# A change to a kernel

A Trainium2 kernel in Tile. Each change is traced through the code before it is run; then its result is given, and at the end why.

## The inputs

From the reference program:

~~~python
D_MODEL = 1024
BATCH = 1
SEQ = 2048
DEPTH = 1
HEAD_DIM = 64
A_Q_HEADS = 8
A_KV_HEADS = 2
A_GROUP = A_Q_HEADS // A_KV_HEADS
B_HEADS = 4
B_V_DIM = 2 * HEAD_DIM
A_Q = A_Q_HEADS * HEAD_DIM
A_KV = A_KV_HEADS * HEAD_DIM
B_QK = B_HEADS * 2 * HEAD_DIM
B_V = B_HEADS * B_V_DIM
MIX_WIDTH = A_Q + B_V
IN_WIDTH = A_Q + 2 * A_KV + 2 * B_QK + B_V
D_FF = 4 * D_MODEL
GRID_W = 64
ROPE_THETA = 10000.0
REL_BUCKETS = 32
REL_MAX_DIST = 128
Q_BLOCK = 128
EPS = 1e-6
kernel_name = "hymba_style_gqa_diffattn_encoder_layer"
_drawn_inputs = setup_inputs
def setup_inputs(seed: int = 0) -> dict:
    key = jax.random.key(seed)
    ks = jax.random.split(key, 20)
    f32 = jnp.float32
    nrm = lambda k, shape, s: jax.random.normal(k, shape, f32) * s
    return {
        "x": nrm(ks[0], (BATCH, SEQ, D_MODEL), 1.0),
        "attn_norm_g": 1.0 + nrm(ks[1], (DEPTH, D_MODEL), 0.05),
        "w_in": nrm(ks[2], (DEPTH, D_MODEL, IN_WIDTH), D_MODEL ** -0.5),
        "a_q_norm_g": 1.0 + nrm(ks[3], (DEPTH, HEAD_DIM), 0.05),
        "a_k_norm_g": 1.0 + nrm(ks[4], (DEPTH, HEAD_DIM), 0.05),
        "b_q_norm_g": 1.0 + nrm(ks[5], (DEPTH, HEAD_DIM), 0.05),
        "b_k_norm_g": 1.0 + nrm(ks[6], (DEPTH, HEAD_DIM), 0.05),
        "lambda_q1": nrm(ks[7], (DEPTH, HEAD_DIM), 0.1),
        "lambda_k1": nrm(ks[8], (DEPTH, HEAD_DIM), 0.1),
        "lambda_q2": nrm(ks[9], (DEPTH, HEAD_DIM), 0.1),
        "lambda_k2": nrm(ks[10], (DEPTH, HEAD_DIM), 0.1),
        "b_subln_g": 1.0 + nrm(ks[11], (DEPTH, B_V_DIM), 0.05),
        "rel_bias": nrm(ks[12], (REL_BUCKETS, B_HEADS), 0.5),
        "w_out": nrm(ks[13], (DEPTH, MIX_WIDTH, D_MODEL), MIX_WIDTH ** -0.5),
        "mlp_norm_g": 1.0 + nrm(ks[14], (DEPTH, D_MODEL), 0.05),
        "w_up": nrm(ks[15], (DEPTH, D_MODEL, D_FF), D_MODEL ** -0.5),
        "w_down": nrm(ks[16], (DEPTH, D_FF, D_MODEL), D_FF ** -0.5),
    }
def setup_inputs(seed=0):
    import zlib
    import numpy as np
    out = dict(_drawn_inputs(seed))
    spreads = {}
    factors = {'a_q_norm_g': 8.0,
     'a_k_norm_g': 8.0,
     'lambda_k1': 23.44,
     'lambda_q2': 31.866,
     'lambda_k2': 53.156,
     'lambda_q1': 8.0}
    for name, (base, spread) in spreads.items():
        noise = np.random.default_rng([zlib.crc32(name.encode()), seed]).standard_normal(out[name].shape)
        drawn = base * np.exp(spread * noise) if base else spread * noise
        out[name] = __import__('jax').numpy.asarray(drawn.astype(out[name].dtype))
    for name, factor in factors.items():
        out[name] = (out[name] * factor).astype(out[name].dtype)
    return out
~~~

## The kernel

This version passes the check below. Parts that the changes do not touch are left out, as marked.

~~~python
import math
from contextlib import ExitStack
import numpy as np
import concourse.bass as bass
import concourse.bacc as bacc
import concourse.tile as tile
from concourse import mybir
from concourse.bass_utils import run_bass_kernel_spmd
F32 = mybir.dt.float32
F32R = mybir.dt.float32r
AF = mybir.ActivationFunctionType
ALU = mybir.AluOpType
AX = mybir.AxisListType
PSUM = bass.MemoryType.PSUM
DRAM = bass.MemoryType.DRAM
P = 128
D = 1024
S = 2048
NT = S // P
ND = D // P
HD = 64
DFF = 4096
EPS = 1e-6
LAMBDA_INIT = 0.8 - 0.6 * math.exp(0.0)
BIGNEG = -3.0e38
GROUPS = ("A", "B0", "B1")
def w_in_columns(rows, group):
    if group == "A":
        return rows[:, 0:768]
    c0 = 0 if group == "B0" else 256
    return rows[:, 768:2304].rearrange("p (s c) -> p s c", s=3)[:, :, c0 : c0 + 256]
# ... lines 32 to 42 stand in the diff
    def pools(self, es, **fixed):
        return lambda n, b, **k: es.enter_context(self.tc.tile_pool(name=n, bufs=b, reuse_waits="tile", **fixed, **k))
    def constants(self, pool):
        nc, ap = self.nc, self.ap
        self.ident = pool.tile([P, P], F32, name="ident")
        self.dma(self.ident, ap["ident"])
        self.ones = pool.tile([P, 1], F32, name="ones")
        nc.vector.memset(self.ones, 1.0)
        self.mhalf = pool.tile([P, 16], F32, name="mhalf")
        nc.vector.memset(self.mhalf, -0.5)
        self.g_mix = pool.tile([P, 1], F32, name="g_mix")
        self.r_a = pool.tile([P, 8, NT], F32, name="r_a")
# ... lines 55 to 60 stand in the diff
        self.vb_d = pool.tile([2, S, 512], F32R, name="vb_d")
        self.va_d = pool.tile([S, P], F32, name="va_d")
        self.bias_d = pool.tile([4, 4096], F32, name="bias_d")
        self.bias_rep = pool.tile([4, P, 4096], F32, name="bias_rep")
        self.mix_d = pool.tile([D, S], F32, name="mix_d")
        self.hb_d = pool.tile([2, 4, P, 4, 512], F32, name="hb_d")
        self.ht_d = pool.tile([2, 4, P, 4, 512], F32, name="ht_d")
        self.wt_d = pool.tile([16, P, 512], F32, name="wt_d")
        self.us_d = pool.tile([7, 8, P, 16, P], F32, name="us_d")
        self.x1_d = pool.tile([S, D], F32, name="x1_d")
    def prologue(self, pool, wk, pst):
# ... lines 72 to 75 left out
        for i, n in enumerate(("lambda_q1", "lambda_k1", "lambda_q2", "lambda_k2")):
# ... lines 77 to 80 left out
        sm = pool.tile([P, 2], F32, name="sm")
        nc.vector.tensor_reduce(sm, pr, AX.X, ALU.add)
        ex = pool.tile([P, 2], F32, name="ex")
        nc.scalar.activation(ex, sm, AF.Exp)
        nc.vector.tensor_tensor(self.neglam, ex[:, 1:2], ex[:, 0:1], ALU.subtract)
        nc.vector.tensor_scalar(self.neglam, self.neglam, -LAMBDA_INIT, None, op0=ALU.add)
        top = pool.tile([P, 1], F32, name="top")
        nc.vector.tensor_reduce(top, sm, AX.X, ALU.max)
# ... lines 89 to 93 left out
        for i in range(8):
            cs = slice(i * 512, (i + 1) * 512)
            oh = wk([512], "onehot")
            self.dma(oh[0:32, :], ap["onehot"][:, cs])
            ps = pst.tile([P, 512], F32, name="pt")
            nc.tensor.matmul(ps[0:4, :], rb, oh[0:32, :], start=True, stop=True)
            fr = wk([512], "frow")
            nc.vector.tensor_copy(fr[0:4, :], ps[0:4, :])
            self.dma(self.bias_d[:, cs], fr[0:4, :])
            yield
        for h in range(4):
            for i in range(2):
                rows = slice(i * HD, (i + 1) * HD)
                self.dma(self.bias_rep[h, rows, :], self.bias_d[h : h + 1, :].broadcast_to([HD, 4096]))
                yield
    def rstd(self, pool, ss, n, scale, name):
        nc = self.nc
        ms = pool.tile([P, n], F32, name=name + "_ms")
        nc.vector.tensor_scalar(ms, ss, scale, EPS, op0=ALU.mult, op1=ALU.add)
# ... lines 113 to 128 left out
            pt = pst.tile([P, 4, P], F32, name="pt")
            for k in range(4):
                j = half * 4 + k
                nc.tensor.transpose(pt[:, k, :], xt[:, j * P : (j + 1) * P], self.ident)
            put(half, pt)
    def projections(self):
        nc, tc, ap = self.nc, self.tc, self.ap
# ... lines 136 to 141 stand in the diff
            psq = pool("psq", 2, space=PSUM)
            def wk(shape, name):
                t = wkp.tile([P, 640], F32, name=name, tag="wk")
                n = int(np.prod(shape))
                t = t[:, 0:n]
                return t.rearrange("p (a b) -> p a b", b=shape[1]) if len(shape) == 2 else t
            hs = {}
            def hidden(t):
                xt = xp.tile([P, D], F32, name="xt")
                self.dma(xt, ap["x"][0, t * P : (t + 1) * P, :])
                if t < NT - 1:
                    hi = hp.tile([P, ND, P], F32R, name="h_hi")
                    lo = hp.tile([P, ND, P], F32R, name="h_lo")
                else:
                    hi = xp.tile([P, ND, P], F32R, name="hx_hi", tag="xt")
                    lo = xp.tile([P, ND, P], F32R, name="hx_lo", tag="xt")
                sl = lambda a, half: a[:, half * 4 : half * 4 + 4, :]
                self.norm_transpose(xt, hi, sm, psh, "h", lambda half, pt: self.split(sl(hi, half), sl(lo, half), pt))
                hs[t] = hi, lo
            g_in = cst.tile([P, ND], F32, name="g_in")
            w = {}
            def weights(g, stage=None):
                w[g] = wp[g].tile([P, ND, 768], F32R, name="w_hi" + g), wp[g].tile([P, ND, 768], F32R, name="w_lo" + g)
                wh, wl = w[g]
                if stage:
                    raws = wp[GROUPS[-1]].tile([P, ND, 768], F32, name="w_raw" + g, tag=stage)
                for j in range(ND):
                    raw = raws[:, j, :] if stage else xp.tile([P, D], F32, name="xt")[:, 0:768]
                    src = w_in_columns(ap["w_in"][0, j * P : (j + 1) * P, :], g)
                    self.dma(raw if g == "A" else raw.rearrange("p (s c) -> p s c", s=3), src)
                    gj = g_in[:, j : j + 1]
                    nc.scalar.activation(wh[:, j, :], raw, AF.Copy, scale=gj)
                    nc.vector.scalar_tensor_tensor(wl[:, j, :], raw, gj, as32(wh[:, j, :]), op0=ALU.mult, op1=ALU.subtract)
                    if g == GROUPS[0] and j == ND // 2:
                        hidden(1)
            def gains():
# ... lines 178 to 180 left out
                for i, n in enumerate(("q", "k")):
# ... lines 182 to 190 left out
            def heads(t, g):
                ts = slice(t * P, (t + 1) * P)
# ... lines 193 to 197 left out
                for ps, c0, n in ((pq, 0, 512), (pv, 512, 256)):
                    for j in range(ND):
                        for k, (a, b) in enumerate(((hi, wh), (hi, wl), (lo, wh))):
                            nc.tensor.matmul(
                                ps, a[:, j, :], b[:, j, c0 : c0 + n],
                                start=(j == 0 and k == 0), stop=(j == ND - 1 and k == 2),
# ... lines 204 to 209 left out
                for ps, h0, h1 in parts:
                    nc.scalar.activation(sq[:, h0 * HD : h1 * HD], ps, AF.Square)
                ss = sm.tile([P, nh], F32, name="qss")
                nc.vector.tensor_reduce(ss, per_head(sq), AX.X, ALU.add)
                r = self.rstd(sm, ss, nh, 1.0 / HD, "qk")
                qn = wk([nh, HD], "qn")
                for ps, h0, h1 in parts:
                    rb = r[:, h0:h1].rearrange("p (h o) -> p h o", o=1).broadcast_to([P, h1 - h0, HD])
                    nc.vector.tensor_tensor(qn[:, h0:h1, :], per_head(ps), rb, ALU.mult)
                qo = wk([nh, HD], "qo")
                if isA:
                    va = sm.tile([P, P], F32, name="va")
                    nc.scalar.copy(va, pv[:, 128:256])
                    self.dma(self.va_d[ts, :], va)
                    cs = sm.tile([P, 2, HD], F32, name="cs")
                    self.dma(cs, ap["rope"][ts, :].rearrange("p (a d) -> p a d", a=2))
                    cg = sm.tile([P, 2, HD], F32, name="cg")
                    sg = sm.tile([P, 2, HD], F32, name="sg")
                    nc.gpsimd.tensor_tensor(cg, gq, cs[:, 0:1, :].broadcast_to([P, 2, HD]), ALU.mult)
                    nc.gpsimd.tensor_tensor(sg, gs, cs[:, 1:2, :].broadcast_to([P, 2, HD]), ALU.mult)
                    t2 = wk([nh, HD], "t2")
                    for i, (h0, h1) in enumerate(((0, 8), (8, 10))):
# ... lines 232 to 235 left out
                        for half in range(2):
                            b0 = half * 32
                            for part in range(2):
                                o0, i0 = b0 + part * 16, b0 + (1 - part) * 16
                                nc.vector.tensor_tensor(
                                    t2[:, h0:h1, o0 : o0 + 16], qn[:, h0:h1, i0 : i0 + 16],
                                    sg[:, i : i + 1, o0 : o0 + 16].broadcast_to([P, n, 16]), ALU.mult,
                                )
                    nc.vector.tensor_tensor(qo, qo, t2, ALU.add)
                else:
                    for i in range(2):
                        hsl = slice(4 * i, 4 * i + 4)
# ... lines 248 to 252 left out
                    for i in range(2):
                        self.dma(self.vb_d[i, ts, bi * 256 : bi * 256 + 256], vt[:, i, :])
                nb = nh // 2
                qf = qo.rearrange("p h d -> p (h d)")
                oh = op.tile([P, 5, P], F32R, name="oh")
                ol = op.tile([P, 5, P], F32R, name="ol")
                for b0 in range(0, nb, 4):
# ... lines 260 to 263 left out
                    self.split(oh[:, b0 : b0 + n, :], ol[:, b0 : b0 + n, :], pt[:, 0:n, :])
                spans = [(0, 0, 5)] if isA else [(0, 5 + 2 * bi, 2), (2, 9 + 2 * bi, 2)]
                for i, src in enumerate((oh, ol)):
                    for s0, d0, n in spans:
                        dst = self.qkT[i, d0 * P : (d0 + n) * P, ts].rearrange("(b p) t -> p b t", p=P)
                        self.dma(dst, src[:, s0 : s0 + n, :])
# ... lines 270 to 284 left out
            side = self.prologue(sm, wk, pst)
            for n, (t, g) in enumerate(items):
# ... lines 287 to 292 left out
    def attention(self):
        with ExitStack() as es:
            pool = self.pools(es)
            psc = pool("ps_sc", 3, space=PSUM)
            self.ps_score = lambda name: psc.tile([P, 512], F32, name=name, tag="score")
            self.ps_tb, self.ps_ob = pool("ps_tb", 1, space=PSUM), pool("ps_ob", 1, space=PSUM)
            self.ps_sa, self.ps_oa = pool("ps_sa", 2, space=PSUM), pool("ps_oa", 1, space=PSUM)
            self.attn, self.a_queries = [], []
# ... lines 301 to 307 stand in the diff
            step = lambda g: next(g, None)
            for n in range(16 * 32 + 40):
                for g, at in ((b_scores, 0), (a_maxima, 8)):
                    if n % 16 == at:
                        for _ in range(16):
                            step(g)
                if n % 2 == 0 and n >= 32:
# ... lines 315 to 317 left out
            for g in (a_values, b_values):
                for _ in g:
                    pass
    def b_scores(self, kp, tp, qp, sp, sm):
        nc = self.nc
        for h in range(4):
            src = self.bias_rep[h]
            T = {}
            K = [kp.tile([P, S], F32R, name="Kb") for _ in range(2)]
# ... lines 327 to 333 left out
            for qc in range(S // QB):
# ... lines 335 to 342 left out
                for qb in range(QB // P):
                    qg = qc * (QB // P) + qb
                    Pm, ls = [], []
                    for c in range(2):
                        Sm = sp.tile([P, S], F32, name="Sm")
                        mx = sm.tile([P, 4], F32, name="mx")
                        for kk in range(4):
                            ks = slice(kk * 512, kk * 512 + 512)
                            ps = self.ps_score("ps_s")
                            for i in range(2):
                                nc.tensor.matmul(
                                    ps, Q[:, c, i, qb * P : (qb + 1) * P], K[c][:, ks], start=(i == 0), stop=(i == 1)
# ... lines 355 to 357 left out
                            nc.vector.tensor_tensor_reduce(
                                out=Sm[:, ks], in0=ps, in1=T[t0][:, o - t0 : o - t0 + 512], scale=1.0, scalar=BIGNEG,
                                op0=ALU.add, op1=ALU.max, accum_out=mx[:, kk : kk + 1],
# ... lines 361 to 363 left out
                        negm = sm.tile([P, 1], F32, name="negm")
                        nc.vector.tensor_reduce(negm, mx, AX.X, ALU.max, negate=True)
                        if c == 0:
                            nc.vector.tensor_tensor(negm, negm, self.lns, ALU.add)
                        l = self.l_b[:, h, qg : qg + 1] if c == 0 else sm.tile([P, 1], F32, name="l1")
                        nc.scalar.activation(Sm, Sm, AF.Exp, bias=negm, accum_out=l)
                        Pm.append(Sm)
                        ls.append(l)
                        if c == 0:
                            yield
                    cf = sm.tile([P, 1], F32, name="cf")
# ... lines 375 to 377 left out
                    nc.gpsimd.tensor_tensor(Pm[0], Pm[0], Pm[1], ALU.add)
                    attn.append(Pm[0])
                    if qb == QB // P - 1:
                        self.attn.append((h, q0, attn))
                    yield
    def b_values(self, vp, ptp, op):
        nc = self.nc
        NQ = QB // P
        for h in range(4):
            V = [vp.tile([P, NT, P], F32R, name="Vb") for _ in range(2)]
            for i in range(2):
                self.dma(V[i], self.vb_d[i, :, h * P : (h + 1) * P].rearrange("(n p) e -> p n e", p=P))
            for qc in range(S // QB):
                hh, q0, attn = self.attn.pop(0)
                assert hh == h
                po = self.ps_ob.tile([P, QB], F32, name="po_b")
                for kp2 in range(NT // 2):
# ... lines 395 to 399 left out
                    th = ptp.tile([P, 2, QB], F32R, name="th")
                    tl = ptp.tile([P, 2, QB], F32R, name="tl")
                    self.split(th, tl, pt.rearrange("p k b q -> p k (b q)"))
                    for kk in range(2):
                        kb = kp2 * 2 + kk
                        for n, (a, b) in enumerate(((0, th), (1, th), (0, tl))):
                            nc.tensor.matmul(
                                po, V[a][:, kb, :], b[:, kk, :],
# ... lines 408 to 414 left out
    def a_maxima(self, kp, qp, sm):
        nc = self.nc
        NQ = QA // P
        for g in range(2):
# ... lines 419 to 425 left out
            for h0 in (g * 4, g * 4 + 2):
                for q0 in range(0, S, QA):
# ... lines 428 to 430 left out
                    for i, dst in ((0, Q[0:HD]), (0, Q[HD:P]), (1, Q1[0:HD])):
                        self.dma(dst, self.qkT[i, r0 : r0 + P, q0 : q0 + QA].rearrange("(c p) t -> p c t", c=2))
                    for i in range(2):
                        negms = sm.tile([P, NQ], F32, name="negma")
                        for qb in range(NQ):
                            mx = sm.tile([P, 4], F32, name="mxa")
                            for kk in range(4):
                                ps = self.ps_score("ps_m")
                                nc.tensor.matmul(
                                    ps, Q[:, i, qb * P : (qb + 1) * P], K[:, kk * 512 : kk * 512 + 512], start=True, stop=True
                                )
                                nc.vector.tensor_reduce(mx[:, kk : kk + 1], ps, AX.X, ALU.max)
                                if kk < 3:
                                    yield
                            nc.vector.tensor_reduce(negms[:, qb : qb + 1], mx, AX.X, ALU.max, negate=True)
# ... lines 446 to 453 left out
                        if i:
                            self.a_queries.append((g, h0, q0, K, K1, Q, Q1))
                        yield
    def a_values(self, pp, ap_, op, vp):
        nc = self.nc
        pending = None
        v_a = vp.tile([P, NT, P], F32, name="v_a")
        self.dma(v_a, self.va_d.rearrange("(n p) e -> p n e", p=P))
        for _ in range(4 * S // QA):
            g, h0, q0, K, K1, Q, Q1 = self.a_queries.pop(0)
            po = self.ps_oa.tile([P, QA], F32, name="po_a")
            acc = ap_.tile([P, 2, QA], F32, name="acc")
            prev = None
            for kb in range(NT):
                ks = slice(kb * P, (kb + 1) * P)
                pt = pp.tile([P, 2, QA], F32, name="pta")
                for i in range(2):
                    ps = self.ps_sa.tile([P, QA], F32, name="ps_a")
                    nc.tensor.matmul(ps, K[:, ks], Q[:, i, :], start=True, stop=False)
                    nc.tensor.matmul(ps, K1[:, ks], Q1[:, i, :], start=False, stop=True)
                    ex = nc.scalar.activation(pt[:, i, :], ps, AF.Exp)
                if kb:
                    nc.gpsimd.tensor_tensor(acc, prev if kb == 1 else acc, pt, ALU.add)
# ... lines 477 to 491 left out
                if kb == NT - 1:
                    pending = (acc, h0, q0)
# ... lines 494 to 498 left out
    def row_sums(self, acc, h0, q0):
        nc = self.nc
        NQ = QA // P
        for i in range(2):
            pl = self.ps_sa.tile([P, NQ, P], F32, name="ps_a")
            for qb in range(NQ):
                nc.tensor.transpose(pl[:, qb, :], acc[:, i, qb * P : (qb + 1) * P], self.ident)
            l = self.r_a[:, h0 + i, q0 // P : q0 // P + NQ]
            nc.vector.tensor_reduce(l, pl, AX.X, ALU.add)
        l = self.r_a[:, h0 : h0 + 2, q0 // P : q0 // P + NQ]
        nc.vector.reciprocal(l, l)
    def out_proj(self):
        nc, tc, ap = self.nc, self.tc, self.ap
        TC = 256
# ... lines 513 to 525 stand in the diff
            self.dma(gain, ap["mlp_norm_g"].rearrange("o (j p) -> p (o j)", p=P))
            for j in range(ND):
                raw = stage.tile([P, D], F32, name="wo_raw", tag="stage")
                self.dma(raw, ap["w_out"][0, j * P : (j + 1) * P, :])
                wh.append(wp[j].tile([P, D], F32R, name=f"wo_hi{j}"))
                wl.append(wp[j].tile([P, D], F32R, name=f"wo_lo{j}"))
                self.split(wh[j], wl[j], raw)
            rb = sm.tile([P, 4, NT], F32, name="rb_b", bufs=1)
            def subnorm(q):
                bs = slice(q * 4, q * 4 + 4)
                ps2 = pss.tile([P, 4, 4], F32, name="ps_ss")
                for h in range(4):
                    for c in range(2):
                        raw = mp.tile([P, TC], F32, name="m_raw")
                        t0 = q * 512 + c * TC
                        self.dma(raw, self.mix_d[(4 + h) * P : (5 + h) * P, t0 : t0 + TC])
                        sq = sm.tile([P, TC], F32, name="osq")
                        nc.scalar.activation(sq, raw, AF.Square)
# ... lines 544 to 548 left out
                lb = self.l_b[:, :, bs]
                v0, v1, wi = (sm.tile([P, 4, 4], F32, name=n) for n in ("ov0", "ov1", "owi"))
                nc.vector.scalar_tensor_tensor(v0, lb, EPS, lb, op0=ALU.mult, op1=ALU.mult)
                nc.vector.tensor_scalar(v0, v0, 1e-36, None, op0=ALU.max)
                nc.vector.scalar_tensor_tensor(v1, ps2, 1.0 / P, v0, op0=ALU.mult, op1=ALU.add)
                for h in range(4):
                    nc.gpsimd.tensor_tensor(rb[:, h, bs], v1[:, h, :], self.mhalf[:, 0:4], ALU.pow)
# ... lines 556 to 560 left out
                nc.vector.tensor_tensor(rb[:, :, bs], rb[:, :, bs], v1, ALU.mult)
            chunks = {}
            def prepare(tc_):
# ... lines 564 to 566 left out
                m2 = m2b if tc_ % 2 else m2a
                mh = m2.tile([P, ND, TC], F32R, name="m_hi")
                ml = m2.tile([P, ND, TC], F32R, name="m_lo")
                for j in range(ND):
                    raw = mp.tile([P, TC], F32, name="m_raw")
                    self.dma(raw, self.mix_d[j * P : (j + 1) * P, t0 : t0 + TC])
                    pr = psr.tile([P, NB, P], F32, name="pr")
                    prf = pr.rearrange("p a b -> p (a b)")
                    bs = slice(tc_ * NB, (tc_ + 1) * NB)
                    if j < 4:
                        re = sm.tile([P, NB, 2 * HD], F32, name="re")
                        src = self.r_a[:, 2 * j : 2 * j + 2, bs].rearrange("p h (b o) -> p h b o", o=1)
# ... lines 579 to 581 left out
                        nc.vector.tensor_tensor(raw, raw, prf, ALU.mult)
                    else:
# ... lines 584 to 586 left out
                        nc.vector.scalar_tensor_tensor(raw, raw, self.g_mix, prf, op0=ALU.mult, op1=ALU.mult)
                    self.split(mh[:, j, :], ml[:, j, :], raw)
                chunks[tc_] = mh, ml
            def block(tc_, b, before=None):
                mh, ml = chunks[tc_]
                r0 = tc_ * TC + b * P
                rows = slice(r0, r0 + P)
                xt = xp.tile([P, D], F32, name="xo")
                self.dma(xt, ap["x"][0, rows, :])
                for dh in range(2):
                    cs = slice(dh * 512, dh * 512 + 512)
                    py = psy.tile([P, 512], F32, name="py")
                    for j in range(ND):
                        for k, (a, w) in enumerate(((mh, wh), (mh, wl), (ml, wh))):
                            nc.tensor.matmul(
                                py, a[:, j, b * P : (b + 1) * P], w[j][:, cs],
                                start=(j == 0 and k == 0), stop=(j == ND - 1 and k == 2),
                            )
                    nc.vector.tensor_tensor(xt[:, cs], py, xt[:, cs], ALU.add)
# ... lines 606 to 608 left out
                hf = hp.tile([P, ND, P], F32, name="h2_f")
# ... lines 610 to 613 left out
                nc.scalar.activation(flat, xt, AF.Copy, scale=r)
                def put(half, pt):
                    sl = slice(half * 4, half * 4 + 4)
                    g = gain[:, sl].rearrange("p (j o) -> p j o", o=1).broadcast_to([P, 4, P])
                    nc.vector.tensor_tensor(hf[:, sl, :], pt, g, ALU.mult)
                self.transposes(flat, pst, put)
                c, th, s_ = r0 // 1024, (r0 // 512) % 2, (r0 // P) % 4
# ... lines 621 to 631 stand in the diff
            subnorm(1)
            prepare(0)
            for tc_ in range(8):
                if tc_ < 7:
                    prepare(tc_ + 1)
                else:
                    self.mlp_begin(early)
                if tc_ == 4:
                    self.up_load(0)
                    self.up_load(1)
                    self.B[0] = {n: self.operand(0, n) for n in self.RIGHT[:3]}
# ... lines 643 to 649 left out
    RIGHT = ("B11", "B21", "T2", "T3", "T1", "B22", "T4")
    NF = DFF // 256
    def right_sums(self, b11, b12, b21, b22, new, done):
        g = self.nc.gpsimd
        t = [new() for _ in range(3)]
        g.tensor_tensor(t[0], b12, b11, ALU.subtract)
        done(0, t[0])
        g.tensor_tensor(t[1], b22, t[0], ALU.subtract)
        done(1, t[1])
        g.tensor_tensor(t[2], b22, b12, ALU.subtract)
        done(2, t[2])
        t.append(new())
        g.tensor_tensor(t[3], b21, t[1], ALU.subtract)
# ... lines 663 to 672 stand in the diff
            self.in_place(t)
        return t
    def in_place(self, t):
        self.split(t[:, 0], t[:, 1], as32(t[:, 1]))
    ROUND = [(e, i) for lo, hi in ((0, 3), (3, 7)) for e in range(2) for i in range(lo, hi)]
    def item(self, s):
        d, r = divmod(s, 14)
        e, i = self.ROUND[r]
# ... lines 681 to 687 stand in the diff
        if n >= 2 * self.NF:
            return
        g = self.nc.gpsimd
# ... lines 691 to 697 stand in the diff
            self.ops[n] = {"A11": a11, "A12": a12, "A22": a22, "S1": x, "S2": y}
        else:
            g.tensor_tensor(x, a11, a21, ALU.subtract)
# ... lines 701 to 709 stand in the diff
            t = self.small_slot().rearrange("p h (j f) -> p h j f", f=P)
            self.split(t[:, 0], t[:, 1], self.ops[n][self.LEFT[i]])
            self.W[s] = t
    BANK = "YXYYZVY"
    def up_product(self, s):
        n, i = self.item(s)
# ... lines 716 to 723 stand in the diff
            for k, (wk, h) in enumerate(((0, 0), (0, 1), (1, 0))):
                self.nc.tensor.matmul(
                    ps, w[:, wk, j, :], b[:, h, j, :], skip_group_check=not start,
                    start=(start and j == 0 and k == 0), stop=(j == 3 and k == 2),
# ... lines 728 to 735 stand in the diff
    def mlp_first(self):
        for s in self.EARLY:
            self.up_product(s)
    def mlp_up(self, es):
# ... lines 740 to 749 stand in the diff
        todo = {}
# ... lines 751 to 757 stand in the diff
            return t
        def act(t, src):
            nc.scalar.activation(t, src, AF.Relu)
            nc.scalar.activation(t, t, AF.Square)
            return t
# ... lines 763 to 769 stand in the diff
            return t
        def after(s):
            n, i = self.item(s)
            x = val.setdefault(n, {})
            ps = self.PS[n, self.BANK[i]]
            if i in (0, 2, 3):
# ... lines 776 to 802 stand in the diff
            self.B[0][n] = self.operand(0, n, both=False)
        splits = {2: "T3", 4: "T1", 5: "B22", 6: "T4"}
        for s in range(7, 9):
            self.up_split(s)
        d = 14
        done = 14 * (self.NF - 1)
        for s in range(last + 1):
# ... lines 810 to 820 left out
            if r == 0:
                self.up_sums(n0 + 1, 1)
            elif r == 1:
                self.up_load(n0 + 2)
            elif r == 5:
                self.up_load(n0 + 3)
                self.up_sums(n0 + 2, 0)
# ... lines 828 to 833 stand in the diff
                self.B.setdefault(1, {})[name] = t
                later(s + 5, lambda t=t: self.in_place(t))
            if done <= s < last:
                self.down_early(r)
            for f in todo.pop(s, ()):
                f()
        for k in range(10, 16):
# ... lines 841 to 844 left out
    ORDER = ("B11", "B21", "B22", "T2", "T3", "T1", "T4")
    TERMS = {"B11": ("11",), "B21": ("21",), "B22": ("22",), "T2": ("00",), "T3": ("22", "12"), "T1": ("12", "11"), "T4": ("21", "00")}
    def w_down(self, blk, k, n=1):
        if blk == "00":
            return self.wt_d[k : k + n].rearrange("k p d -> p k d")
        fh, dh = int(blk[0]) - 1, int(blk[1]) - 1
        src = self.ap["w_down"][0].rearrange("(k h p) d -> h p k d", h=2, p=P)
        return src[fh, :, k : k + n, dh * 512 : dh * 512 + 512]
    def quad(self, i, k):
# ... lines 854 to 868 stand in the diff
    def fill_piece(self, i, k):
# ... lines 870 to 876 stand in the diff
        self.split(w[:, 0], w[:, 1], self.pending.pop((i, k)))
    STEPS = [(i, b) for i in range(7) for b in range(8)]
# ... lines 879 to 885 stand in the diff
        if m < len(self.STEPS):
            self.in_place(self.U[m])
    def down_early(self, r):
        if r in (3, 4, 5):
            self.u_load(r - 3)
        if r in (2, 6, 10):
            self.prepare_early({2: 0, 6: 4, 10: 8}[r])
        if r in (6, 8):
            self.u_split(r // 2 - 3)
        for k in {7: (0, 1), 8: (2,), 9: (3,), 10: (4,), 11: (5,), 12: (6,), 13: (7, 8, 9)}.get(r, ()):
            self.fill_piece(0, k)
        if r == 13:
            self.prepare_early(12)
    def mlp_down(self):
        nc, ap = self.nc, self.ap
        H = 512
        NK = DFF // 256
# ... lines 903 to 909 stand in the diff
            y12 = [keep.tile([P, H], F32, name=f"y12_{b}") for b in range(8)]
            def rows(half, b):
                t0 = (b // 4) * 1024 + half * 512 + (b % 4) * P
                return slice(t0, t0 + P)
            def plus(t, a, b, e=nc.vector):
                e.tensor_tensor(t, a, b, ALU.add)
            goes = {"B21": (0, 0), "B22": (0, 1), "T1": (1, 1), "T4": (1, 0)}
            def x1(i, b):
                n = self.ORDER[i]
# ... lines 919 to 925 stand in the diff
                return t
            def finish(i, b, ps, t):
                n = self.ORDER[i]
                store = lambda half, dh, t: (lambda: self.dma(out[0, rows(half, b), dh * H : dh * H + H], t))
                if n == "B11":
                    nc.scalar.copy(U[b], ps)
                elif n == "B22":
                    plus(y12[b], ps, t)
                elif n in ("T2", "T3"):
                    plus(U[b], ps, U[b])
                    if n == "T2":
                        plus(y12[b], y12[b], U[b], nc.gpsimd)
                else:
                    plus(t, ps, t)
                    if n == "T1":
                        plus(y12[b], ps, y12[b])
                        return [store(1, 1, t), store(0, 1, y12[b])]
# ... lines 943 to 949 stand in the diff
                nc.gpsimd.tensor_tensor(a, a, b, ALU.subtract)
                nc.gpsimd.tensor_tensor(a, c, a, ALU.subtract)
                return lambda: self.dma(self.wt_d[k], a)
            behind = []
            for m, (i, b) in enumerate(self.STEPS):
                x = x1(i, b)
                if m:
                    self.u_load(m + 2)
                if m < 16:
                    behind.append(t2(m))
# ... lines 960 to 966 stand in the diff
                if i < 6:
                    for k in range(6, 16) if b == 7 else (b - 1,) if b else ():
                        self.fill_piece(i + 1, k)
                ps = psd.tile([P, H], F32, name="pd")
                u = self.U.pop(m)
                for k in range(NK):
                    w = self.D.pop((i, k)) if b == 7 else self.D[i, k]
                    for q, (h, g) in enumerate(((0, 0), (0, 1), (1, 0))):
                        nc.tensor.matmul(
                            ps, u[:, h, k, :], w[:, g, :], start=(k == 0 and q == 0), stop=(k == NK - 1 and q == 2)
                        )
                for f in behind:
                    f()
                behind = finish(i, b, ps, x)
            for f in behind:
                f()
    def build(self):
        tc = self.tc
        with tc.tile_pool(name="const", bufs=1) as const, tc.tile_pool(name="dram", bufs=1, space=DRAM) as dram:
            self.constants(const)
            self.dram(dram)
# ... lines 988 to 997 stand in the diff
                self.mlp_down()
def _rope_table():
    rows = np.repeat(np.arange(S // 64), 64).astype(np.float32)
    cols = np.tile(np.arange(64), S // 64).astype(np.float32)
    half = HD // 2
    inv = (np.float32(1.0) / (np.float32(10000.0) ** (np.arange(0, half, 2, dtype=np.float32) / np.float32(half)))).astype(np.float32)
    ar, ac = (rows[:, None] * inv[None, :]).astype(np.float64), (cols[:, None] * inv[None, :]).astype(np.float64)
# ... lines 1005 to 1007 left out
def _onehot():
    rel = np.arange(4096) - 2047
    n = np.abs(rel)
    large = 8 + sum((n >= e).astype(np.int64) for e in (12, 16, 23, 32, 46, 64, 91))
# ... lines 1012 to 1017 left out
def kernel(**inputs):
# ... lines 1019 to 1021 left out
    given["ident"] = np.eye(P, dtype=np.float32)
    given["rope"] = _rope_table()
    given["onehot"] = _onehot()
    for name, v in given.items():
        a = np.ascontiguousarray(v)
        arrays[f"in_{name}"] = a
        ap[name] = nc.dram_tensor(f"in_{name}", a.shape, mybir.dt.from_np(a.dtype), kind="ExternalInput").ap()
    ap["out"] = nc.dram_tensor("out_y", (1, S, D), F32, kind="ExternalOutput").ap()
# ... lines 1030 to 1033 left out
~~~

## The check

Each version is built for the chip and then run in the instruction-level simulator with its race detector on. The run must end, and the outputs must be finite and agree with the reference within bounds. A version can fail by a data race, a semaphore race, a deadlock, NaN or inf, wrong values, a read of memory that it has not written, or a refusal by the build. The simulator fills memory that was never written with NaN and refuses most reads of bytes that still belong to an earlier tile. Tile gives a tile its slot at its first write; tiles of one tag take their slots in the order in which the code first writes them, while other ready work may be reordered; a deadlock over slots is found when the kernel is built.

## Change 1, to the kernel above

~~~diff
--- before.py
+++ after.py
@@ -32,11 +32,34 @@
 QA, QB = 512, 256
 def as32(ap):
     return ap.bitcast(F32)
+class Ring:
+    def __init__(self, pool, name, n):
+        self.name, self.places, self.order, self.users = name, [], [], {}
+        self.extend(pool, n)
+    def extend(self, pool, n):
+        k = len(self.places)
+        self.places += [pool(f"{self.name}{q}", 1) for q in range(k, k + n)]
+        self.order += range(k, k + n)
+    def take(self, shape, dtype, name, kept=False):
+        q = self.order.pop(0)
+        t = self.places[q].tile(shape, dtype, name=name, tag=self.name)
+        if kept:
+            self.users[id(t)] = [t, q, 1]
+        else:
+            self.order.append(q)
+        return t
+    def hold(self, t):
+        self.users[id(t)][2] += 1
+    def free(self, t):
+        u = self.users[id(t)]
+        u[2] -= 1
+        if not u[2]:
+            del self.users[id(t)]
+            self.order.append(u[1])
 class Builder:
     def __init__(self, nc, tc, ap):
         self.nc, self.tc, self.ap = nc, tc, ap
         self.raw, self.ops, self.W, self.PS, self.B, self.U, self.D, self.pending = ({} for _ in range(8))
-        self.slots = 0
     def dma(self, out, in_):
         fix = lambda a: as32(a) if a.dtype == F32R else a
         return self.nc.sync.dma_start(fix(out), fix(in_))
@@ -55,6 +78,7 @@
         self.l_b = pool.tile([P, 4, NT], F32, name="l_b")
         self.neglam = pool.tile([P, 1], F32, name="neglam")
         self.gain = pool.tile([P, ND], F32, name="g_mlp")
+        pool.tile([P, 96], F32, name="const_pad")
         self.lns = pool.tile([P, 1], F32, name="lns")
     def dram(self, pool):
         self.qkT = pool.tile([2, 13 * P, S], F32R, name="qkT_d")
@@ -136,6 +160,7 @@
         with ExitStack() as es:
             pool = self.pools(es)
             cst, xp, hp, wkp, op, sm = pool("swc", 1), pool("sx", 3), pool("sh", 2), pool("swk", 6), pool("so", 2), pool("ssm", 2)
+            pool("spad", 1).tile([P, 48], F32, name="s_pad")
             wp = {g: pool("w" + g, 1) for g in GROUPS}
             psh = pool("psh", 2, space=PSUM)
             pst = pool("pst", 2, space=PSUM)
@@ -301,7 +326,8 @@
             values_a = pool("ap", 3), pool("aa", 2), pool("ao", 1), pool("av", 1)
             values_b = pool("bv", 3), pool("bp", 2), pool("bo", 2)
             maxima_a = pool("ak", 1), pool("aq", 2)
-            scores_b = pool("bk", 3), pool("bt", 1), pool("bq", 2), pool("bs", 6), pool("bsm", 4)
+            bs = pool("bs", 6)
+            scores_b = pool("bk", 3), pool("bt", 1), pool("bq", 2), bs, pool("bsm", 4)
             maxima_a += (pool("asm", 4),)
             b_scores, b_values = self.b_scores(*scores_b), self.b_values(*values_b)
             a_maxima, a_values = self.a_maxima(*maxima_a), self.a_values(*values_a)
@@ -513,13 +539,13 @@
         NB = TC // P
         with ExitStack() as es:
             pool = self.pools(es)
-            m2b, xp, hp, hsp, stage = pool("om_b", 1), pool("ox", 2), pool("oh", 1), pool("ohs", 3), pool("ows", 1)
-            wp = [pool(f"ow{j}", 1) for j in range(ND)]
+            m2b, xp, hp, stage = pool("om_b", 1), pool("ox", 2), pool("oh", 2), pool("ows", 1)
+            wp = {j: pool(f"ow{j}", 1) for j in reversed(range(ND))}
             small = pool("osx", 2)
             psy, pst = pool("psy", 2, space=PSUM), pool("psto", 3, space=PSUM)
             early = ExitStack()
             pool = self.pools(early)
-            mp, sm, m2a = pool("om", 6), pool("osm", 2), pool("om_a", 1)
+            m2a, mp, sm = pool("om_a", 1), pool("om", 6), pool("osm", 2)
             pss, psr = pool("psss", 1, space=PSUM), pool("psr", 2, space=PSUM)
             wh, wl = [], []
             gain = self.gain
@@ -621,11 +647,11 @@
                 ts = slice(s_ * P, s_ * P + P)
                 for dh in range(2):
                     self.dma(self.hb_d[c, 2 * dh + th, :, :, ts], hf[:, dh * 4 : dh * 4 + 4, :])
-                if th:
+                if th and not c:
                     old = stage.tile([P, 2, 4, P], F32, name="h_old", tag="stage")
                     for dh in range(2):
                         self.dma(old[:, dh], self.hb_d[c, 2 * dh, :, :, ts])
-                    new = lambda: hsp.tile([P, 4, P], F32, name="h_sum")
+                    new = lambda: self.sums.take([P, 4, P], F32, "h_sum")
                     done = lambda i, t: self.dma(self.ht_d[c, i, :, :, ts], t)
                     self.right_sums(old[:, 0], hf[:, 0:4], old[:, 1], hf[:, 4:8], new, done)
             subnorm(0)
@@ -663,10 +689,7 @@
         done(3, t[3])
     PLACE = {"B11": 0, "B12": 1, "B21": 2, "B22": 3, "T1": 0, "T2": 1, "T3": 2, "T4": 3}
     def operand(self, c, n, both=True):
-        if n in self.RIGHT[:3]:
-            t = self.first.tile([P, 2, 4, 512], F32R, name=f"hop_{n}", tag="big")
-        else:
-            t = self.big.tile([P, 2, 4, 512], F32R, name=f"hop_{n}", tag="big")
+        t = (self.first if n in self.RIGHT[:3] else self.big).take([P, 2, 4, 512], F32R, f"hop_{n}")
         src = (self.hb_d if n[0] == "B" else self.ht_d)[c, self.PLACE[n]]
         self.dma(t[:, 1], src)
         if both:
@@ -681,7 +704,7 @@
         return 2 * d + e, i
     def up_load(self, n):
         if n < 2 * self.NF:
-            self.raw[n] = self.raws.tile([P, ND, 256], F32, name="wu_raw", tag="raw")
+            self.raw[n] = self.raws.take([P, ND, 256], F32, "wu_raw")
             f = n % self.NF
             self.dma(self.raw[n], self.ap["w_up"][0, :, f * 256 : f * 256 + 256].rearrange("(j p) f -> p j f", p=P))
     def up_sums(self, n, part):
@@ -691,7 +714,7 @@
         a11, a12, a21, a22 = (
             self.raw[n][:, k * 4 : k * 4 + 4, i * P : i * P + P] for i in range(2) for k in range(2)
         )
-        x, y = (self.sums.tile([P, 4, P], F32, name="w_sum", tag="sum") for _ in range(2))
+        x, y = (self.sums.take([P, 4, P], F32, "w_sum") for _ in range(2))
         if part == 0:
             g.tensor_tensor(x, a21, a22, ALU.add)
             g.tensor_tensor(y, x, a11, ALU.subtract)
@@ -701,9 +724,7 @@
             g.tensor_tensor(y, a12, self.ops[n]["S2"], ALU.subtract)
             self.ops[n].update(S3=x, S4=y)
     def small_slot(self):
-        pool = self.wop[0] if self.slots % 9 < 7 else self.wop[1]
-        self.slots += 1
-        return pool.tile([P, 2, 512], F32R, name="w_op", tag="op")
+        return self.wop.take([P, 2, 512], F32R, "w_op")
     def up_split(self, s):
         if s < 14 * self.NF:
             n, i = self.item(s)
@@ -716,8 +737,7 @@
         kind = self.BANK[i]
         start = i in (0, 1, 4, 5)
         if start:
-            pool = self.acc[0] if (n % 2, kind) in ((0, "Y"), (0, "X"), (1, "Y")) else self.acc[1]
-            self.PS[n, kind] = pool.tile([P, 512], F32, name="ps" + kind, tag="acc")
+            self.PS[n, kind] = self.acc[n % 2, kind].tile([P, 512], F32, name="ps" + kind, tag="acc")
         ps = self.PS[n, kind]
         w, b = self.W.pop(s), self.B[n // self.NF][self.RIGHT[i]]
         for j in range(4):
@@ -728,8 +748,8 @@
                 )
     def mlp_begin(self, early):
         early.close()
-        self.wop = [self.right("uw", 7)]
-        self.acc = [self.right("psua", 3, space=PSUM)]
+        self.wop = Ring(self.right, "uw", 7)
+        self.acc = {k: self.right(f"psu{k[1]}{k[0]}", 1, space=PSUM) for k in ((0, "Y"), (0, "X"), (1, "Y"))}
         for s in range(7):
             self.up_split(s)
     EARLY = (0, 1, 3)
@@ -740,10 +760,11 @@
         nc = self.nc
         H = 512
         pool = self.pools(es)
-        vp = pool("uv", 15)
-        self.wop.append(self.right("uw2", 2))
-        self.big = self.right("uh", 4)
-        self.acc.append(pool("psub", 5, space=PSUM))
+        vp = Ring(pool, "uv", 15)
+        self.wop.extend(self.right, 2)
+        self.big = Ring(self.right, "uh", 4)
+        for k in ((1, "X"), (0, "Z"), (0, "V"), (1, "Z"), (1, "V")):
+            self.acc[k] = pool(f"psu{k[1]}{k[0]}", 1, space=PSUM)
         es.enter_context(self.tc.manual_schedule())
         val = {}
         last = 14 * self.NF - 1
@@ -751,7 +772,7 @@
         def later(s, f):
             todo.setdefault(s, []).append(f)
         def v(name):
-            return vp.tile([P, H], F32, name=name, tag="v")
+            return vp.take([P, H], F32, name, kept=True)
         def add(name, a, b):
             t = v(name)
             nc.vector.tensor_tensor(t, a, b, ALU.add)
@@ -763,7 +784,10 @@
         def store(s, n, name, t):
             c, f = divmod(n, self.NF)
             dst = self.us_d[self.LEFT.index(name), c * 4 : c * 4 + 4, :, f, :].rearrange("b p t -> p b t")
-            later(s, lambda: self.dma(dst, t.rearrange("p (b t) -> p b t", t=P)))
+            def f():
+                self.dma(dst, t.rearrange("p (b t) -> p b t", t=P))
+                vp.free(t)
+            later(s, f)
         def sub(a, b, op=ALU.subtract):
             t = v("us")
             nc.gpsimd.tensor_tensor(t, a, b, op)
@@ -776,27 +800,59 @@
                 x[i] = v("uy")
                 nc.scalar.copy(x[i], ps)
             elif i == 1:
-                t = add("c11", ps, x.pop(0))
+                t = add("c11", ps, x[0])
+                vp.free(x.pop(0))
                 x["a11"] = act(t, t)
+                vp.hold(t)
                 store(s + 2, n, "A11", t)
             elif i == 4:
-                t = add("c22", ps, x.pop(3))
-                x["z"] = add("z", ps, x.pop(2))
+                t = add("c22", ps, x[3])
+                vp.free(x.pop(3))
+                x["z"] = add("z", ps, x[2])
+                vp.free(x.pop(2))
                 x["a22"] = act(t, t)
+                vp.hold(t)
                 store(s + 2, n, "A22", t)
             elif i == 5:
-                a21 = add("c12", ps, x.pop("z"))
+                a21 = add("c12", ps, x["z"])
+                vp.free(x.pop("z"))
                 act(a21, a21)
                 s1 = sub(a21, x["a22"], ALU.add)
                 s3 = sub(x["a11"], a21)
                 x["s2"] = sub(s1, x["a11"])
+                vp.hold(x["s2"])
+                for t in (a21, x["a11"], x["a22"]):
+                    vp.free(t)
                 for name, t in (("S1", s1), ("S3", s3), ("S2", x["s2"])):
                     store(s + 4, n, name, t)
             else:
                 a12 = act(v("c21"), ps)
+                vp.hold(a12)
                 store(s + 2, n, "A12", a12)
                 store(s + 5, n, "S4", sub(a12, x["s2"]))
+                vp.free(a12)
+                vp.free(x["s2"])
                 del val[n]
+        def late_sums(s, s_):
+            ts = slice(s_ * P, s_ * P + P)
+            b = [vp.take([P, 4, P], F32, "h_old", kept=True) for _ in range(4)]
+            for i, t in enumerate(b):
+                self.dma(t, self.hb_d[1, i, :, :, ts])
+            def f():
+                t = []
+                def new():
+                    t.append(vp.take([P, 4, P], F32, "h_sum", kept=True))
+                    return t[-1]
+                self.right_sums(*b, new, lambda i, t: None)
+                def g():
+                    for i in range(4):
+                        self.dma(self.ht_d[1, i, :, :, ts], t[i])
+                    for x in t:
+                        vp.free(x)
+                later(s + 6, g)
+                for x in b:
+                    vp.free(x)
+            later(s + 3, f)
         for s in self.EARLY:
             after(s)
         for n in self.RIGHT[3:]:
@@ -828,6 +884,8 @@
                 self.up_sums(n0 + 2, 1)
             elif r == 8:
                 self.up_sums(n0 + 3, 0)
+            if r == 5 and 1 <= s // d <= 4:
+                late_sums(s, s // d - 1)
             if n == self.NF - 1:
                 name = self.RIGHT[i]
                 t = self.operand(1, name, both=False)
@@ -854,15 +912,15 @@
         return (16 * i + k) % 24 >= 8
     def prepare_piece(self, i, k):
         terms = self.TERMS[self.ORDER[i]]
-        a = self.da.tile([P, 512], F32, name="wd_a")
+        a = self.da.take([P, 512], F32, "wd_a")
         self.dma(a, self.w_down(terms[0], k)[:, 0])
         if len(terms) > 1:
-            b = self.db.tile([P, 512], F32, name="wd_b")
+            b = self.db.take([P, 512], F32, "wd_b")
             self.dma(b, self.w_down(terms[1], k)[:, 0])
             self.nc.gpsimd.tensor_tensor(a, a, b, ALU.subtract)
         self.pending[i, k] = a
     def prepare_early(self, k):
-        t = self.raws.tile([P, 4, 512], F32, name="wd_raw", tag="raw")
+        t = self.raws.take([P, 4, 512], F32, "wd_raw")
         self.dma(t, self.w_down(self.TERMS[self.ORDER[0]][0], k, 4))
         for q in range(4):
             self.pending[0, k + q] = t[:, q, :]
@@ -870,7 +928,7 @@
         if not self.quad(i, k):
             self.D[i, k] = self.small_slot()
         elif k % 4 == 0:
-            t = self.big.tile([P, 2, 4, 512], F32R, name="wd_q", tag="big")
+            t = self.big.take([P, 2, 4, 512], F32R, "wd_q")
             for q in range(4):
                 self.D[i, k + q] = t[:, :, q, :]
         w = self.D[i, k]
@@ -879,7 +937,7 @@
     def u_load(self, m):
         if m < len(self.STEPS):
             i, b = self.STEPS[m]
-            t = self.first.tile([P, 2, 4, 512], F32R, name="u_op", tag="big")
+            t = self.first.take([P, 2, 4, 512], F32R, "u_op")
             self.U[m] = t.rearrange("p h a (k t) -> p h (a k) t", t=P)
             self.dma(self.U[m][:, 1], self.us_d[self.RIGHT.index(self.ORDER[i]), b])
     def u_split(self, m):
@@ -903,7 +961,7 @@
         out = ap["out"]
         with ExitStack() as es:
             pool = self.pools(es)
-            self.da, self.db, keep, xp = pool("dra", 7), pool("drb", 2), pool("dk", 1), pool("dx", 4)
+            self.da, self.db, keep, xp = Ring(pool, "dra", 7), Ring(pool, "drb", 2), pool("dk", 1), Ring(pool, "dx", 4)
             psd = pool("psd", 4, space=PSUM)
             es.enter_context(self.tc.manual_schedule())
             U = [keep.tile([P, H], F32, name=f"U{b}") for b in range(8)]
@@ -919,7 +977,7 @@
                 if n not in goes:
                     return None
                 half, dh = goes[n]
-                t = xp.tile([P, H], F32, name="x1")
+                t = xp.take([P, H], F32, "x1")
                 self.dma(t, self.x1_d[rows(half, b), dh * H : dh * H + H])
                 if n != "B22":
                     plus(t, t, U[b], nc.gpsimd)
@@ -943,7 +1001,7 @@
                     return [store(*goes[n], t)]
                 return []
             def t2(k):
-                a, b, c = self.da.tile([P, H], F32, name="wd_a"), *(self.db.tile([P, H], F32, name="wd_b") for _ in range(2))
+                a, b, c = self.da.take([P, H], F32, "wd_a"), *(self.db.take([P, H], F32, "wd_b") for _ in range(2))
                 self.dma(a, self.w_down("12", k)[:, 0])
                 self.dma(b, self.w_down("11", k)[:, 0])
                 self.dma(c, self.w_down("22", k)[:, 0])
@@ -960,7 +1018,8 @@
                 if i < 6:
                     for k in (6, 7) if b == 6 else (b,) if b < 6 else ():
                         self.prepare_piece(i + 1, k)
-                    for k in {5: (8, 9, 10), 6: (11, 12), 7: (13, 14, 15)}.get(b, ()):
+                    sums = len(self.TERMS[self.ORDER[i + 1]]) > 1
+                    for k in ({5: (8, 9, 10), 6: (11, 12), 7: (13, 14, 15)} if sums else {7: range(8, 16)}).get(b, ()):
                         self.prepare_piece(i + 1, k)
                 if m:
                     self.u_split(m + 1)
@@ -988,10 +1047,10 @@
             self.projections()
             self.attention()
             with ExitStack() as keep, ExitStack() as es:
-                self.first = self.pools(keep)("uf", 3)
+                self.first = Ring(self.pools(keep), "uf", 3)
                 self.right = self.pools(keep, side="right")
                 pool = self.pools(es)
-                self.raws, self.sums = pool("uraw", 2), pool("usum", 6)
+                self.raws, self.sums = Ring(pool, "uraw", 2), Ring(pool, "usum", 6)
                 self.out_proj()
                 self.mlp_up(es)
                 es.close()
~~~

### Trace

1. The hunks in order.
- `Ring` is added: each place is its own one-buffer pool. `take` pops the front place and, unless `kept`, appends it at once.
- `const_pad` (384 B) and `s_pad` (192 B) are added; `bs` is opened first in attention.
- `out_proj`: `hsp` goes, `oh` has 2 buffers, and `ow*` and `om_a` are reordered. Sums for c=1 are skipped there.
- `first`, `big`, `raws`, `sums` and `wop` become rings, and `acc` becomes one pool per bank.
- `mlp_up`: `vp` is a ring of 15 with counted frees; `late_sums` makes the c=1 sums.
- `mlp_down`: `da` (7), `db` (2) and `xp` (4) are rings. For single-term operands, pieces 8 to 15 are all prepared at b=7.

2. Pads and space. Growth is 384 B, 192 B, and one extra `h2_f` (4 KiB) against three removed `h_sum` tiles (6 KiB). The pads are never read. PSUM bank counts stay 3 + 5.

3. Does `late_sums` compute the same sums? The old call took B11 = `hb_d[c,0]`, B12 from `hf[:,0:4]` (dh=0, th=1, index 1), B21 index 2 and B22 index 3. The new `b` is `hb_d[1,0..3]` in that order, and `g` writes `ht_d[1, i]` for i 0..3. Its last write is at step 14·4+5+6 = 67, and the `ht_d[1]` operands are read only once n = NF-1 = 15, from step 98 on. The order is right.

4. Can `vp` run out (`order.pop(0)` on an empty list)? Take one round, with `after(s)` at step s.
- The previous round's last store (S4) is at r=13+5, which is r=4 of the next, so it is gone by r=5.
- At the end of r=5: c11 and uy2 for each e, so 4, plus 4 `h_old` = 8.
- r=8: `after` for i=5 peaks at 12 and leaves 10; `f` then takes 4, giving 14, and frees 4.
- r=9: a12 and S4 give 12, and the A22 store brings it to 11. r=10: 12. r=11: 13, then `g` frees four.
- The peak is 14 of 15. Counts balance: c11, c22, S2 and c21 have one `hold` and two frees.

5. `sums` with 6 places: w_sum pairs recur every third pair. `up_sums(n0+1, 1)` at r=0 takes the place of S1 and S2 of n0. The prefill covers splits 0 to 8, so a split lead of about nine leaves those read already. The exact split call is in lines 810 to 820, which are left out.

6. `wop`: after seven takes the order is 0..6 again and `extend` appends 7, 8. Tiles 7 and 8 therefore land on places 0 and 1, holding W[0] and W[1], which `EARLY` has consumed. Tile 9 lands on place 2 (W[2]), read by product 2. Is that a cycle? If split 9 is emitted at step 0, it waits for a PE product whose own inputs precede the split: W[2], T2 and bank Y after `after(0)`. PE does not wait for split 9. The same holds for tiles 11, 12 and 13 against products 4, 5 and 6, going by printed lines. The code already writes ahead of a later reader elsewhere: `fill_piece` at b=7 precedes the matmuls that release the quads. No cycle closes here.

7. `first` and `big`: the takes B11, B21, T2 and T3, T1, B22, T4 recur in that order for c=1, each place last read by the product of the same i. `u_load(0..2)` follows at r=3, 4, 5. These close by matching order.

8. `da` in `mlp_down`, for i=0. `ORDER[1]` is "B21" with one term, so `sums` is False and the dictionary is `{7: range(8, 16)}`. For b=0..7, m=b<16, so each step also runs `behind.append(t2(m))` before the prepares. Write tN for the `a` of `t2(N)` and kN for the pieces of operand 1. The takes from `da` are:
t0, k0, t1, k1, t2, k2, t3, k3, t4, k4, t5, k5, t6, k6, k7, t7, k8, k9, k10, k11, k12, k13, k14, k15.
With 7 places, none kept, every take reuses the place of the take seven before it.

9. Through b=6: k7 (index 14) reuses k3 (index 7), filled at b=4. At b=7: t7 (15) reuses t4, stored at m=4. k8 reuses k4, k9 reuses t5, k10 reuses k5 (filled at b=6) and k11 reuses t6, stored at the end of m=6. k12 and k13 reuse k6 and k7, whose fills come later in the same step. Those splits do not depend on k12, and the quad or small slots they need are freed by PE in this step, so they can pass.

10. k14 is index 22 and reuses index 15, which is t7. Who reads t7 last? `t2` returns `lambda: self.dma(self.wt_d[k], a)`. That closure sits in `behind`, and `for f in behind: f()` runs after the matmuls of m=7, after all eight `prepare_piece(1, 8..15)`. Both accesses go through `self.dma`, that is `nc.sync.dma_start`.

11. So on the sync queue the load `self.dma(a, self.w_down(terms[0], k)[:, 0])` for k14 stands ahead of the store of t7 to `wt_d[7]`, and it may start only when t7's place is released, which needs that store. The Trainium skill's DMA page says a semaphore wait happens on the issuing sequencer before dispatch, so the store cannot get past the waiting load. Could the scheduler swap the two? `es.enter_context(self.tc.manual_schedule())` is entered in `mlp_down`, so the written order stands. The cycle is closed on one queue.

12. Did the old code escape? At b=7 it took only t7, k13, k14, k15, having prepared 8 to 12 at b=5 and 6. Three takes after t7 do not wrap seven buffers. The change moved eight takes behind t7, one too many for the ring. The same recurs at i=1, b=7, since B22 also has one term and m=15 is below 16.

13. Remaining rings: `db` gives two places to b and c of `t2`, both read by gpsimd inside the same call. `xp` with 4 places takes one tile per step; its stores come at the end of the next step, well before four takes.

14. Weighing: data order and frees hold, and the `vp` peak fits. The wrap of `da` at m=7 does not depend on timing: the k14 load waits for a store queued behind it on sync. The build's slot check is expected to find this deadlock.

Verdict before the run: it deadlocks (chance of passing: 6 in 100).

### Result

The version deadlocked.

~~~text
DeadlockException: Deadlock detected!
Tile wd_a_25979 (needed by I-25980, InstDMACopy from kernel.py::65) is waiting for a slot of tag 'dra' of pool 'dra1' (bufs=1); all of that tag's slots are held by wd_a_25959.
If the tiles on a line above must be live at the same time, raise bufs= for their tag or give some of them another tag.
  line 1089, in kernel: with tile.TileContext(nc, schedule_with_timeline_sim=True) as tc:
~~~

## Trying a fix

Steps 10 and 11 found it. Place `dra1` is index 15 and 22 modulo 7, so `wd_a_25959` is t7 and `wd_a_25979`, loaded by I-25980, is k14. A repair must take t7 after k8 to k15; moving `t2(m)` below the fills also mends m=15.

~~~diff
--- before.py
+++ after.py
@@ -1014,6 +1014,4 @@
                 if m:
                     self.u_load(m + 2)
-                if m < 16:
-                    behind.append(t2(m))
                 if i < 6:
                     for k in (6, 7) if b == 6 else (b,) if b < 6 else ():
@@ -1027,4 +1025,6 @@
                     for k in range(6, 16) if b == 7 else (b - 1,) if b else ():
                         self.fill_piece(i + 1, k)
+                if m < 16:
+                    behind.append(t2(m))
                 ps = psd.tile([P, H], F32, name="pd")
                 u = self.U.pop(m)
~~~

In the new order t6 is index 14 and k8 to k15 are 15 to 22, so k14 reuses t6, already stored. k15 waits for the split of k8, and t7 (23) for that of k9; neither split needs a later load. Place 2 of t7 returns at k3 of the next operand, after its store. The left-out body of `split`, and faults in values or races that the build stop hid, remain the risk. Chance of passing: 80 in 100.

The patched version passed the check.

The run confirms that taking t7 after k15 removes the deadlock and that nothing behind it fails in the simulator; the patched version was not run on a chip. The patch cures the fault and keeps the rings. It gives up having the loads of `t2` queued ahead of the prepares and fills. "must take t7 after k8 to k15" is false: a `da` ring of nine places would also separate them, if the space allows.

## Why change 1 failed

The rule that decides the case is that a place is reused only after the last reader of its tile, and under `manual_schedule()` that reader must not stand behind the new tile's load on the same queue. The message gives the held place; the printed `Ring`, `t2` and `dma` give the tiles, the reader and the queue. That `manual_schedule()` keeps the written order is inferred from its name, and both runs agree with it.

Before the change, `da` was one pool of seven buffers, and three takes, for pieces 13 to 15, followed `t2(7)` before its store. Counted from the tile of `t2(7)`, no eighth tile was asked of it before that tile's store.

On a chip. The build stops while the instructions are being ordered, so no program exists and nothing reaches a chip.

The trace in hindsight. Steps 8 to 11 decided it.
Step 12 is false in "one too many for the ring": six takes can follow `t2(7)` before its place recurs, so eight are two more. Its "moved eight takes behind t7" is false too: pieces 13 to 15 already stood there, so the change moved five.
Step 9 is false in "the quad or small slots they need are freed by PE in this step": k6 and k7 are filled into the quad that was taken with k4 at b=5, so they need no new slot; its conclusion holds.
Step 1 is false in "`bs` is opened first in attention": the pools of `values_a` and `values_b` and the first two of `maxima_a` are opened before it, and it only comes ahead of the other `scores_b` pools and of `asm`.
Step 13 is false in "takes one tile per step": `x1` returns None for operands not in `goes`, so it is at most one; the conclusion holds.
Step 3 is false in "from step 98 on": n = 15 first comes at r = 3, so step 101; its order still holds.
Steps 5 and 6 rested on left-out split calls; the patched version leaves those lines as they are and passed, which settles them for the checker. Step 12's recurrence at i = 1 was never reached in the failing version; the patch covers it as well.

To carry over. When buffers become a strict rotation under a manual schedule, number the takes in written order, across steps as well, and find the take one ring length after each tile. If that tile's last reader stands behind the new tile's first write on the same queue, or waits for something that does, the order closes a cycle; a deferred store is one such reader.
